# A change to a kernel

A Trainium2 kernel in Tile. Each change is traced through the code before it is run; then its result is given, and at the end why.

## The inputs

From the reference program:

~~~python
D_MODEL = 1024
BATCH = 1
SEQ = 512
DEPTH = 2
N_META = 16
HEAD_DIM = 64
D_MIX = D_MODEL
GROUP_W = D_MIX // 4
N_HEADS = GROUP_W // HEAD_DIM
D_FF = 4 * D_MODEL
RET_CHUNK = 64
GLA_CHUNK = 16
ROPE_BASE = 10000.0
RWKV_DECAY_RANK = 64
RWKV_A_RANK = 64
RWKV_V_RANK = 32
RWKV_G_RANK = 160
S5_CH = 16
S5_GROUPS = GROUP_W // S5_CH
S5_STATE = 64
NORM_EPS = 1e-6
RWKV_LN_EPS = 64e-5
RET_COLS = 4 * GROUP_W
HGRN_COLS = 4 * GROUP_W
RWKV_SPLITS = (GROUP_W, GROUP_W, GROUP_W, RWKV_DECAY_RANK, RWKV_A_RANK, RWKV_G_RANK)
RWKV_COLS = sum(RWKV_SPLITS)
S5_COLS = GROUP_W
N_IN = RET_COLS + HGRN_COLS + RWKV_COLS + S5_COLS
kernel_name = 'hybrid_parallel_heads_ret_hgrn2_rwkv7_s5'
_first_inputs = setup_inputs
_narrow_inputs = setup_inputs
~~~

The reference program's inputs, by name, type and shape:

~~~text
x: float32 [1, 512, 1024]
meta_tokens: float32 [16, 1024]
norm_mix_g: float32 [2, 1024]
w_in: float32 [2, 1024, 3360]
hgrn_lb_logits: float32 [2, 256]
hgrn_norm_g: float32 [2, 64]
rwkv_mu: float32 [2, 1056]
rwkv_w0: float32 [2, 256]
rwkv_w_up: float32 [2, 64, 256]
rwkv_a0: float32 [2, 256]
rwkv_a_up: float32 [2, 64, 256]
rwkv_g_up: float32 [2, 160, 256]
rwkv_k_k: float32 [2, 256]
rwkv_k_a: float32 [2, 256]
rwkv_r_k: float32 [2, 4, 64]
rwkv_ln_w: float32 [2, 256]
rwkv_ln_b: float32 [2, 256]
rwkv_v0: float32 [1, 256]
rwkv_v_down: float32 [1, 256, 32]
rwkv_v_up: float32 [1, 32, 256]
s5_a_re: float32 [2, 16, 64]
s5_a_im: float32 [2, 16, 64]
s5_log_dt: float32 [2, 16]
s5_b_re: float32 [2, 16, 64, 16]
s5_b_im: float32 [2, 16, 64, 16]
s5_c_re: float32 [2, 16, 16, 64]
s5_c_im: float32 [2, 16, 16, 64]
s5_d: float32 [2, 256]
s5_glu_w: float32 [2, 256, 256]
s5_glu_b: float32 [2, 256]
w_out: float32 [2, 1024, 1024]
norm_ffn_g: float32 [2, 1024]
w_ffn_up: float32 [2, 1024, 4096]
w_ffn_down: float32 [2, 4096, 1024]
norm_f_g: float32 [1024]
~~~

## The kernel

This version passes the check below. Parts that the changes do not touch are left out, as marked.

~~~python
import math, contextlib, numpy as np
import concourse.bass as bass
import concourse.tile as tile
from concourse import mybir
F32=mybir.dt.float32; F32R=mybir.dt.float32r; U8=mybir.dt.uint8; I32=mybir.dt.int32
AF=mybir.ActivationFunctionType; ALU=mybir.AluOpType
T=528; NM=16; PADT=48; TP=576
def consts():
    c={}
    c['ident']=np.eye(128,dtype=np.float32)
    c['onesb']=np.kron(np.eye(2),np.ones((64,64))).astype(np.float32)
    s=np.arange(64)
    rho=(s[:,None]<=s[None,:]); al=(s[:,None]<s[None,:])
    c['gmask']=np.tile(np.concatenate([rho,al],1),(2,1)).astype(np.float32)
    m1=(s[:,None]//32==s[None,:]//32)&(s[:,None]%32<16)&(s[None,:]%32>=16)
    c['m1']=np.tile(m1,(2,1)).astype(np.float32)
    rows=np.arange(12)
    c['dmask']=np.repeat((rows[:,None]//4==np.arange(3)[None,:]),64,1).astype(np.float32)
    f=np.arange(128); w=np.arange(64)
    c['hmask']=np.stack([(f[:,None]//(2*m)==w[None,:]//m)&((f[:,None]//m)%2==0) for m in (1,2,4,8,16,32)],1).astype(np.float32)
    c['causal']=(f[:,None]<=f[None,:]).astype(np.float32)
    half=32
# ... lines 23 to 29 left out
    c['cs']=np.stack([cs,sn],1).astype(f32)
    g=np.ones((128,3,8)); e=np.ones((128,3,8))
    for si,(t0,C,L) in enumerate(LSEGS):
        for u in range(2*C):
            for h in range(2):
                p=-(t0+L*(u%C)+np.arange(L)+1.0)*lg[2*(u//C)+h]
                g[:L,si,2*u+h]=np.exp(p); e[:L,si,2*u+h]=64e-6*np.exp(2*p)
    c['gtab']=g.astype(f32); c['etab']=e.astype(f32)
    c['ind']=np.stack([((rows[:,None]%4)//2==a)&(rows[:,None]%2==f[None,:]//64) for a in range(2)],1).astype(np.float32)
    return c
SEGS=((0,3),(3,6),(6,9))
C05=float(np.float32(math.exp(-0.5)))
class Env:
    pass
import heapq, collections
STEP=1; WARM=6500.0; LEAST=3200.0; SWITCH=.092; KEEP=1.5; WCOLS=256; WCOST=.112; WSAFE=.4; FLB=2; NPRE=3; TURNS=10; NPS=[3,3,1,1]
class _Engine:
    def __init__(s,eng,name,sched): s.eng=eng; s.name=name; s.sched=sched
    def __getattr__(s,op):
        f=getattr(s.eng,op)
        def g(*a,**k): s.sched.record(s.name,op,f,a,k)
        return g
class _Op:
    __slots__=("e","op","f","a","k","deps","pre","cost","succ","ready","cols","nbytes","chain","label","pri","order","mode","at")
TICK=10.24/3
def _box(x):
    sh=x.tensor.shape; st=[1]*len(sh)
    for i in range(len(sh)-2,-1,-1): st[i]=st[i+1]*sh[i+1]
    o=x.offset; dims=[(s,n) for s,n in x.ap if n>1 and s]
    hi=o+sum(s*(n-1) for s,n in dims)
    lo=[]; r=o
    for s in st: lo.append(r//s); r%=s
    up=list(lo)
    for s,n in dims:
        d=next((i for i in range(len(st)) if s%st[i]==0 and sh[i]>1),None)
        if d is None or up[d]+s//st[d]*(n-1)>=sh[d]: return (o,hi,None)
        up[d]+=s//st[d]*(n-1)
    return (o,hi,tuple(zip(lo,up)))
def _meet(a,b):
    if a[0]>b[1] or b[0]>a[1]: return False
    if a[2] is None or b[2] is None: return True
    return all(p<=w and v<=q for (p,q),(v,w) in zip(a[2],b[2]))
def _within(a,b):
    if a==b: return True
    if a[2] is None or b[2] is None: return False
    return all(v<=p and q<=w for (p,q),(v,w) in zip(a[2],b[2]))
class Sched:
    def __init__(s,tc):
        s.tc=tc; nc=s.nc=tc.nc
        s.clk={n:.57 for n in ("tensor","vector","scalar","gpsimd","sync")}; s.queue=(.57,0.0); s.recent=[]; s.tiling=(None,None); s.bank={}; s.tag={}; s.idle=None
        s.prev={}; s.tags={}; s.psum=set(); s.done={}; s.label=''; s.pri=None; s.after=set()
        s.start()
        for n in s.clk: setattr(s,n,_Engine(getattr(nc,n),n,s))
    def __getattr__(s,n): return getattr(s.nc,n)
    def start(s): s.ops=[]; s.wr={}; s.rd={}; s.users={}; s.first={}
    def tile(s,pool,pn,shape,dt,name,tag,bufs,psum=False):
        x=pool.tile(shape,dt,name=name,tag=tag,bufs=bufs)
        n=x.tensor.name
        if psum: s.psum.add(n); s.bank[n]=x; s.tag[n]=tag
        s.tags.setdefault((pn,tag),(bufs,[]))[1].append(n)
        return x
    def record(s,e,op,f,a,k):
        o=_Op(); o.e=e; o.op=op; o.mode=o.at=None; o.f=f; o.a=a; o.k=k; o.succ=[]; o.cols=o.nbytes=0; o.ready=0.0; o.chain=None; o.label=s.label; o.pri=s.pri
        if s.pri is not None: s.pri+=1
        out=k["out"] if "out" in k else a[0]
        ins=[x for x in list(a)+list(k.values()) if hasattr(x,"tensor") and x is not out]
        n=1
        for d in out.shape[1:]: n*=d
        price(o,out,ins,n)
        i=len(s.ops); deps=set()
        if op=="matmul":
            t=(out.tensor.name,out.offset)
            if k.get("start"): s.first[t]=i
            else: o.chain=s.first.get(t)
        if op=="matmul" and not k.get("start") or op=="copy_predicated": ins.append(out)
        for x,w in [(y,0) for y in ins]+[(out,1)]:
            t=x.tensor.name
            b=(0,1<<40,((0,1<<40),)) if t in s.psum else _box(x)
            W=s.wr.setdefault(t,[]); R=s.rd.setdefault(t,[])
            for c,j in W:
                if j!=i and _meet(b,c): deps.add(j)
            if w:
                for c,j in R:
                    if j!=i and _meet(b,c): deps.add(j)
                s.wr[t]=[(c,j) for c,j in W if not _within(c,b)]+[(b,i)]
                s.rd[t]=[(c,j) for c,j in R if j==i or not _within(c,b)]
            else: R.append((b,i))
            u=s.users.setdefault(t,[])
            if not u or u[-1]!=i: u.append(i)
            o.ready=max(o.ready,s.done.get(t,0.0))
        o.deps=deps; o.order=s.after-deps; s.ops.append(o)
    def run(s,key,back=False):
        ops=s.ops; N=len(ops)
        clk={e:0.0 for e in s.clk} if back else dict(s.clk); hw,dma=(0.0,0.0) if back else s.queue; mode,place=s.tiling; recent=collections.deque(s.recent); act=sum(x for _,x in recent); idle=[0]*N
        ready={e:[] for e in clk}; late={e:[] for e in clk}
        left=[len(o.succ if back else o.pre) for o in ops]; at=[0.0 if back else o.ready for o in ops]; T=[0.0]*N; Z=[0.0]*N
        push=heapq.heappush; pop=heapq.heappop
        for i,o in enumerate(ops):
            if not left[i]: push(late[o.e],(at[i],i))
        for _ in ops:
            t=1e18
            for x in clk:
                p=late[x]; r=ready[x]
                while p and p[0][0]<=clk[x]:
                    i=pop(p)[1]; push(r,(key[i],i))
                u=clk[x] if r else p[0][0] if p else 1e18
                if u<t: t=u; e=x
            p=late[e]; r=ready[e]
            while p and p[0][0]<=t:
                i=pop(p)[1]; push(r,(key[i],i))
            if e!="tensor" or back: i=pop(r)[1]; o=ops[i]; c=o.cost
            else:
                x=r[0]
                if ops[x[1]].mode!=mode:
                    y=min((y for y in r if y[0]<x[0]+KEEP and ops[y[1]].mode==mode),default=None)
                    if y is not None: x=y
                if x is r[0]: pop(r)
                else: r.remove(x); heapq.heapify(r)
                i=x[1]; o=ops[i]; c=o.cost
                if s.idle is not None:
                    p=clk[e]; n=0
                    while n<32:
                        while recent and recent[0][0]<p-TICK: act-=recent.popleft()[1]
                        if p+WCOST<=t:
                            if act<WARM: recent.append((p,WCOLS)); act+=WCOLS; n+=1
                            p+=WCOST
                            continue
                        while recent and recent[0][0]<t-TICK: act-=recent.popleft()[1]
                        if act>=LEAST: break
                        recent.append((t,WCOLS)); act+=WCOLS; n+=1; t+=WCOST; p=t
                    idle[i]=n
                    if n: mode=(128,128)
                if o.mode!=mode: c+=SWITCH
                elif o.at is not None and o.at!=place: c=c/2+.006
                mode=o.mode; place=o.at
                recent.append((t,o.cols)); act+=o.cols
            T[i]=t
            if o.nbytes:
                clk[e]=t+.06
                if back: hw=max(hw,t)+max(o.cost,o.nbytes/360e3); z=hw+.65
                else: hw=max(hw,t)+o.cost; z=dma=max(dma,hw+(.784 if e=="scalar" else .65))+o.nbytes/360e3
            else:
                z=clk[e]=t+c
            Z[i]=z
            for j,l in (o.pre if back else o.succ):
                if z+l>at[j]: at[j]=z+l
                left[j]-=1
                if not left[j]: push(late[ops[j].e],(at[j],j))
        return T,Z,(clk,(hw,dma),(mode,place),list(recent),idle)
    def flush(s,turns=0):
        ops=s.ops
        last={}
        for (pn,tag),(bufs,names) in s.tags.items(): last.setdefault(pn,[]).extend(names[-bufs:])
        for (pn,tag),(bufs,names) in s.tags.items():
            for q,t in enumerate(names):
                if t not in s.users: continue
                if q>=bufs: before=[names[q-bufs]]
                else: before=last.get(pn-1,[]) if isinstance(pn,int) else []
                mine=set(s.users[t]); old=set(i for x in before for i in s.users.get(x,[])); at=max([s.done.get(x,0.0) for x in before],default=0.0)
                for i in s.users[t]:
                    if not ops[i].deps&mine: ops[i].deps|=old; ops[i].ready=max(ops[i].ready,at)
        for o in ops: o.pre=[(j,lat(ops[j],o)) for j in o.deps]+[(j,-1e9) for j in o.order]
        for i,o in enumerate(ops):
            for j,l in o.pre: ops[j].succ.append((i,l))
        chain=lambda x: [o.pri-1e9 if o.pri is not None else x[i if o.chain is None else o.chain] for i,o in enumerate(ops)]
        best=None; key=list(range(len(ops)))
        def attempt(key,n):
            nonlocal best
            for it in range(n):
                if it: key=chain([-z for z in s.run([-z for z in Z],True)[1]])
                T,Z,state=s.run(key); m=max(Z)
                if best is None or m<max(best[1]): best=T,Z,state
        attempt(key,1)
        if turns:
            best=None; attempt(chain([-z for z in s.run([-z for z in s.run(key)[1]],True)[1]]),turns)
        T,Z,(s.clk,s.queue,s.tiling,s.recent,idle)=best
        for t in s.users: s.done[t]=max(Z[i] for i in s.users[t])
        for k,i in s.keep_warm(T,idle):
            if k is None: o=ops[i]; e=o.e; x=o.f(*o.a,**o.k)
            else: e="tensor"; x=s.nc.tensor.matmul(s.bank[k][:,:WCOLS],s.idle[:,:128],s.idle[:,:WCOLS],start=True,stop=True)
            if e in s.prev: s.tc.add_manual_dep(x.ins,s.prev[e].ins.name,mybir.DependencyInfo(mybir.DependencyClass.NoSync,mybir.DependencyReason.DATA),reason="order")
            s.prev[e]=x
        s.start()
    def keep_warm(s,T,idle):
        ops=s.ops; order=sorted((t,i) for i,t in enumerate(T))
        first={}
        for t,i in order:
            o=ops[i]
            if o.e=="tensor":
                n=(o.k["out"] if "out" in o.k else o.a[0]).tensor.name
                if n not in first: first[n]=t
        free={}
        for (pn,tag),(bufs,names) in s.tags.items():
            if names[0] not in s.psum: continue
            for q,n in enumerate(names):
                if n in first:
                    old=names[q-bufs] if q>=bufs else None
                    free[n]=0.0 if old is None else s.done.get(old,0.0)
        by={}
        for n in free: by.setdefault(s.tag[n],[]).append((first[n],n))
        for x in by.values(): x.sort()
        out=[]; at=dict.fromkeys(by,0)
        for t,i in order:
            if idle[i]:
                for g,x in by.items():
                    while at[g]<len(x) and x[at[g]][0]<t: at[g]+=1
                f,n=min(((free[x[at[g]][1]],x[at[g]][1]) for g,x in by.items() if at[g]<len(x)),default=(1e9,None))
                p=t-WCOST*idle[i]
                for _ in range(idle[i]):
                    if f+WSAFE<=p: out.append((n,i))
                    p+=WCOST
            out.append((None,i))
        return out
AFTER={"vector":.07,"scalar":.05,"tensor":.165,"gpsimd":.0}
WAIT={"vector":.034,"scalar":.035,"tensor":.054,"gpsimd":.079,"sync":.02}
def lat(p,c):
    if p.nbytes: return .92
    if p.e=="tensor" and c.e=="tensor": return 0.0
    return AFTER[p.e]+(.104 if p.e==c.e=="vector" else .092 if p.e==c.e=="scalar" else WAIT[c.e])
def price(o,out,ins,n):
    e=o.e; op=o.op; d=lambda x: math.prod(x.shape[1:])
    if op=="dma_start":
        flat=all(all(p[0]==q[0]*q[1] for p,q in zip(x.ap[1:],x.ap[2:])) for x in (out,ins[0]))
        o.nbytes=4*n*out.shape[0]; o.cost=.457 if flat or out.shape[0]<64 and out.space!=ins[0].space else .63; return
    if e=="tensor":
        up=lambda x: 32 if x<=32 else 64 if x<=64 else 128
        start=lambda x: x.offset//math.prod(x.tensor.shape[1:])
        K=ins[0].shape[0]; M=out.shape[0]; o.mode=(up(K),up(M)); o.at=(start(ins[0]),start(out)) if min(o.mode)<128 else None
        w=.0045+M/1200.0
        if op=="transpose": o.cols=n*K/128.0; o.cost=w
        elif ins[0].dtype==F32R: o.cols=n*K/128.0; o.cost=max(w,n/2250.0+.004)
        else: o.cols=2*n*K/128.0; o.cost=max(2*w,n/600.0+.003)
        return
    ps=any(str(x.space).endswith(bass.MemoryType.PSUM) for x in ins)
    n=max([n]+[d(x) for x in ins])
    if e=="vector":
        if op=="tensor_tensor_scan": o.cost=.06+n*.00213
        elif op=="copy_predicated": o.cost=.06+n*.00143
        elif op=="reciprocal": o.cost=.11+n*.0063
        elif op in ("tensor_scalar","tensor_copy"): o.cost=.115+n*(.00104 if ps else .0006)
        else: o.cost=.135+n*.00103 if ps else .1+n*.00112
    elif e=="scalar": o.cost=.14+n*.00084+.06*(len(ins)>1)
    elif op=="memset": o.cost=.06+n*.00083
    elif o.k.get("op")==ALU.pow: o.cost=.19+.2035*n
    elif op=="tensor_copy": o.cost=.4+n*.00065
    else: o.cost=.37+n*(.00157 if o.k.get("op")==ALU.subtract else .00205)
def c4(x):
    return x.rearrange("p a (c t) -> p a c t",t=64)
def fl2(x):
    return x.rearrange("p u t -> p (u t)")
def fl(x):
    return x.rearrange("p a c t -> p a (c t)")
def head_rsqrt(E,tag,sq,k,nm,mx,t,u):
# ... lines 283 to 285 left out
    for c in range(k):
        for a in range(2):
            nc.tensor.matmul(p[:,c,a],sq[:,a,64*c:64*c+64],E.onesb[:,0::64],start=True,stop=True)
    nc.vector.tensor_scalar(out=t,in0=p.rearrange("p c a h -> p (c a h)"),scalar1=mx,scalar2=None,op0=ALU.max)
    nc.gpsimd.tensor_tensor(out=t,in0=t,in1=E.mhalf[0:64,0:4*k],op=ALU.pow)
    yield
# ... lines 292 to 296 left out
    for a in range(2):
        q=E.ps([128,64*k],f"hq{a}"+nm,tag)
        nc.tensor.matmul(q,E.ind[:4*k,a],u.rearrange("p c t -> p (c t)"),start=True,stop=True)
        r.append(q)
    return r
def tm_norm(E,po,P,eps,nm,center,tg,scale=1.0/64):
# ... lines 303 to 319 left out
def back(E,tag,xs,pt,n,nm):
    t=E.ps([128,n],f"bk{pt}{tag}{nm}",tag)
    for e,P,x in xs:
        E.nc.tensor.transpose(t[:,e:e+P],x[:P,128*pt:128*pt+128],E.ident[:P,:P])
    return t
LSEGS=((0,1,16),(16,2,128),(272,2,128))
def units(x,L):
    return x.rearrange("p a (c t) -> p (a c) t",t=L)
def tmajor(E,tag,src,L,nm):
    U=src.shape[1]
    p=E.ps([L,U,128],"tm"+nm,tag)
    for u in range(U): E.nc.tensor.transpose(p[:,u],src[:,u],E.ident)
    return p
def lin_attn(E,tag,sg,si,AT,Q,K,v,ds,tot,S,scale,eps,tk,tx,ty):
# ... lines 334 to 338 left out
    xf=x.rearrange("p u h d -> p (u h) d")
    if ds is not None:
        nc.gpsimd.tensor_tensor(out=xf,in0=v.rearrange("p u (h d) -> p (u h) d",h=2),in1=ds.unsqueeze(2).to_broadcast([L,2*U,64]),op=ALU.mult)
    yield
    p=E.ps([128,U,64],"kv"+sg,tag)
    for u in range(U):
        if si==2 and u%2: continue
        for hp in range(2):
            q=slice(64*hp,64*hp+64)
            mm(p[q,u],kt[:,u,q],v[:,u,q],start=True,stop=True)
    pv=p.rearrange("p (a c) d -> p a c d",a=2)
    for hp in range(2):
        q=slice(64*hp,64*hp+64)
        if si==0: nc.scalar.copy(S[q,0,:,hp],pv[q,:,0])
        else:
            for c in range(2 if si==1 else 1):
                if tot is None: TT(out=S[q,i0+c+1,:,hp],in0=S[q,i0+c,:,hp],in1=pv[q,:,c],op=ALU.add)
                else:
                    for a in range(2):
# ... lines 358 to 363 left out
    pf=po.rearrange("p u h d -> p (u h) d")
    if ds is None: nc.scalar.copy(xf,pf)
    else: TT(out=xf,in0=pf,in1=xf,op=ALU.add)
    vv=E.sb([128,2*U],"nv"+sg,"nv"+sg[0],1)[:L]
# ... lines 368 to 376 left out
def gated(E,tag,sg,si,x,g,out):
    nc=E.nc
    t0,C,L=LSEGS[si]; U=2*C
    g_,gz=g
    nc.scalar.activation(g_,gz,AF.Tanh,scale=0.5)
    nc.vector.scalar_tensor_tensor(out=g_,in0=g_,scalar=1.0,in1=gz,op0=ALU.add,op1=ALU.mult)
    p=E.ps([128,2,C*L],"bk"+sg,tag)
    for u in range(U): nc.tensor.transpose(p[:,u//C,L*(u%C):L*(u%C)+L],x[:,u].rearrange("p h d -> p (h d)"),E.ident[:L,:L])
    for a in range(2): out(a,t0,C*L,p[:,a],g_[:,a])
    yield
def states(E,tag,sg,S,k):
    if S is None:
        S=E.sb([128,k+1,2,64],f"S{sg}",tag)
        E.nc.gpsimd.memset(S[:,0],0.0)
    else: E.nc.scalar.copy(S[:,0],S[:,k])
    return S
def hgrn(E,load,par,out,layer,tag="hg"):
    nc=E.nc
    TT=nc.vector.tensor_tensor; STT=nc.vector.scalar_tensor_tensor; TS=nc.vector.tensor_scalar; ACT=nc.scalar.activation
    mm=nc.tensor.matmul
    S=E.sb([128,4,2,2,64],f"Sh{layer}","Sh"); nc.gpsimd.memset(S,0.0)
    A={}; Bd={}
# ... lines 399 to 401 left out
    for si,(t0,C,L) in enumerate(LSEGS):
# ... lines 403 to 406 left out
        Q=load("q",si,"h0"); f_=load("f",si,"h1"); v=load("i",si,"h2")
# ... lines 408 to 414 left out
        F=f_
# ... lines 416 to 418 left out
        QK=st("QK","h4")
        nc.gpsimd.tensor_tensor(out=QK,in0=Q,in1=K,op=ALU.mult)
        TT(out=Q,in0=Q,in1=F,op=ALU.mult)
        AT=A[L]; B=Bd[L]
# ... lines 423 to 425 left out
        def bd(m):
            for hp in range(2):
                q=slice(64*hp,64*hp+64)
                nc.scalar.copy(B[q,:,hp].rearrange("p u (b t) -> p u b t",t=m),Qu.rearrange("p u (b z t) -> p u b z t",z=2,t=m)[q,:,:,1])
# ... lines 430 to 432 left out
        while m<L:
            half=m==64; R=64 if half else L; nb=L//(2*m)
            if li: bd(m); yield
            P=E.ps([R,2*U,L//2],f"lv{m}{sg}",tag)
# ... lines 437 to 442 left out
            N=2*n//(2*m)
# ... lines 444 to 457 left out
        def fin(si=si,sg=sg,x=x,n=n):
            yield
            g=(E.sb([128,2,n],"g"+sg,"h1"),load("g",si,"h3"))
            yield from gated(E,tag,sg,si,x,g,lambda a,t0,w,o,g: out(a,t0,w,o,par['ng'],g))
        if si==0: first=fin()
        else:
            if si==1: yield from first
            yield from fin()
def ret(E,load,cs,out,layer,tag="mx"):
    nc=E.nc
    TT=nc.vector.tensor_tensor; STT=nc.vector.scalar_tensor_tensor; ACT=nc.scalar.activation
    mm=nc.tensor.matmul
    S=E.sb([128,4,2,2,64],f"Sr{layer}","s6"); nc.gpsimd.memset(S,0.0)
    for si,(t0,C,L) in enumerate(LSEGS):
# ... lines 472 to 478 left out
        for nm,ta,tb_ in (("q","s1","s2"),("k","s3","s10")):
            qk.append((load(nm,si,ta),load(nm+"s",si,tb_)))
        yield
        vt=E.sb([128,U,128],"tv"+sg,"s8")[:L]
# ... lines 483 to 487 left out
        Q,K=units(qk[0][0],L),units(qk[1][0],L)
        AT=E.sb([L,U,2,L],"AT"+sg,"s5")
        yield
        for u in range(U):
            P=[E.ps([L,L],f"rs{hp}{u}{sg}",tag) for hp in range(2)]
# ... lines 493 to 500 left out
def rwkv(E,load,par,wts,out,layer,vfirst,tag="rw"):
    nc=E.nc
    TT=nc.vector.tensor_tensor; STT=nc.vector.scalar_tensor_tensor; TS=nc.vector.tensor_scalar; ACT=nc.scalar.activation
    mm=nc.tensor.matmul; V=nc.vector
    c3=lambda x:x.rearrange("p a (c t) -> p (a c) t",t=64)
    def dims(i):
        c0,c1=SEGS[i]
        k=c1-c0; sg=f"L{layer}c{c0}"
        def st(shape,nm,tg=None,bufs=1): return E.sb(shape,f"{nm}_{sg}",tg or "R"+nm,bufs)
        return c0,k,64*k,64*c0,sg,4*k,2*k,st
    at=dict(early=0,rest=0,main=0,fin=0); X_={}; Y_={}
    def early():
        for sn in range(len(SEGS)):
# ... lines 514 to 537 left out
            W=st([128,2*k,65],"W")
# ... lines 539 to 549 left out
    def main():
        Zs=None
        for sn in range(len(SEGS)):
# ... lines 553 to 559 left out
            wl=st([128,2*k,1],"wl"); nc.gpsimd.tensor_copy(wl,W[:,:,64:65])
            for hp,q in enumerate(ha):
                STT(out=rv[q,:,1+hp,:],in0=c3(kk)[q],scalar=-1.0,in1=W[q,:,0:64],op0=ALU.mult,op1=ALU.mult)
                TT(out=bv[q,:,hp,:],in0=c3(aa)[q],in1=Wi[q],op=ALU.mult)
            TT(out=rav[:,:,:,0,:],in0=c4(r),in1=W[:,:,1:65].rearrange("p (a c) t -> p a c t",a=2),op=ALU.mult)
            TT(out=kx,in0=kx,in1=g_,op=ALU.mult)
            for hp,q in enumerate(ha): TT(out=bv[q,:,1-hp,:],in0=c3(kx)[q],in1=Wi[q],op=ALU.mult)
            yield
            Gm=st([128,k,4,128],"Gm")
            Gh=Gm.rearrange("p c (a h) t -> p c a h t",h=2)
            Gf=Gm.rearrange("p c h t -> p (c h) t")
            for pt in range(2):
                G=[E.ps([128,k,128],f"G{hp}{pt}{sg}",tag) for hp in range(2)]
# ... lines 573 to 578 left out
            sa=E.scr[layer][c0//3]; sd=E.sd
            for hp,q in enumerate(ha): nc.sync.dma_start(sa[:,hp::2],Gf[q,hp::2,64:128])
            X=st([4*nb,16,16],"X")
            for b in range(4):
# ... lines 583 to 588 left out
            if layer>0:
# ... lines 590 to 604 left out
                TT(out=zv,in0=vf,in1=zv,op=ALU.add)
            for hp,q in enumerate(ha): nc.scalar.copy(rv[q,:,2-hp,:],c3(zv)[q])
            bo=st([128,2,n],"bo")
            for p in range(2):
# ... lines 609 to 657 left out
            A1=st([128,H,64],"A1"); X1=st([128,H,64],"X1"); E2=st([128,H,64],"E2")
            for hp,q in enumerate(ha):
                TT(out=A1[q],in0=Gf[q,hp::2,64:128],in1=E.m1[q].unsqueeze(1).to_broadcast([64,H,64]),op=ALU.mult)
            yield
            Uu=st([128,H,64],"Uu","Rbkp"); Tat=st([128,H,64],"Tat")
            def each(nm,w,x,y):
                px=E.ps([128,H,w],nm+sg,tag)
                for j in range(nb): mm(px[ha[j%2],j//2],x(ha[j%2],j),y(ha[j%2],j//2),start=True,stop=True)
                return px
            nc.scalar.copy(X1,each("px",64,lambda q,j: A1[q,j//2],lambda q,j: Dm[q,j]))
            yield
            DX=st([128,H,32],"DX","Ru"); lo=[slice(64*hp,64*hp+32) for hp in range(2)]; hi=[slice(64*hp+32,64*hp+64) for hp in range(2)]
# ... lines 670 to 687 left out
            for c in range(k):
                S=E.ps([128,2,64],f"S{c}{sg}",tag)
                for pt in range(2):
                    for q in ha: mm(S[q,pt],Tat[q,2*c+pt],Zs[q,c,pt],start=True,stop=True)
                for hp,q in enumerate(ha): TT(out=tav[q,c,:,64*hp:64*hp+64],in0=S[q],in1=Uu[q,2*c:2*c+2],op=ALU.add)
                yield
                zp=E.ps([128,2,64],f"zp{c}{sg}",tag)
# ... lines 695 to 708 left out
                if r0 or c==k-1:
                    P=r0+64
                    xs.append((64*(c+1)-P,P,tm_norm(E,[x[:P] for x in po],P,64e-5,f"rw{c}{sg}",True,tag)))
                yield
            Y_[sn]=(xs,bo); at["main"]=sn+1
    def fin():
        for sn in range(len(SEGS)):
            nc.label=f'rf{sn}'
            c0,k,n,o0,sg,nb,H,st=dims(sn)
# ... lines 718 to 736 left out
def dve_exp(nc,out,x,w):
    V=nc.vector
    k,r,ki=w
    V.tensor_scalar(out=r,in0=x,scalar1=-87.0,scalar2=88.0,op0=ALU.max,op1=ALU.min)
    V.tensor_scalar(out=k,in0=r,scalar1=LOG2E,scalar2=12582912.0,op0=ALU.mult,op1=ALU.add)
    V.tensor_scalar(out=k,in0=k,scalar1=12582912.0,scalar2=None,op0=ALU.subtract)
# ... lines 743 to 751 left out
def dve_sincos(nc,s,c,x,w):
    V=nc.vector
# ... lines 754 to 756 left out
    P=2*math.pi
# ... lines 758 to 775 left out
def cmul(V,or_,oi,ar,ai,br,bi,t):
    V[0].tensor_tensor(out=or_,in0=ar,in1=br,op=ALU.mult)
    V[0].tensor_tensor(out=t[0],in0=ai,in1=bi,op=ALU.mult)
    V[1].tensor_tensor(out=oi,in0=ar,in1=bi,op=ALU.mult)
    V[1].tensor_tensor(out=t[1],in0=ai,in1=br,op=ALU.mult)
    V[0].tensor_tensor(out=or_,in0=or_,in1=t[0],op=ALU.subtract)
    V[1].tensor_tensor(out=oi,in0=oi,in1=t[1],op=ALU.add)
NCH=132
def s5_small(E,sb,lre,lim,ldt):
    nc=E.nc; V=nc.vector
    def st(nm,dt=F32): return sb([128,16],"s5"+nm,"s5"+nm,1,dt)
    TT=lambda o,a,b,op: V.tensor_tensor(out=o,in0=a,in1=b,op=op)
# ... lines 788 to 803 left out
    for j in range(9):
        c2,s2=(ph,mag) if j==0 else (st(f"c2{j}"),st(f"s2{j}"))
        V.scalar_tensor_tensor(out=s2,in0=s,scalar=2.0,in1=c,op0=ALU.mult,op1=ALU.mult)
        TT(c2,c,c,ALU.mult); TT(t0,s,s,ALU.mult); TT(c2,c2,t0,ALU.subtract)
        us.append((c2,s2)); c,s=c2,s2
    return dict(a=(ar,ai),z=(zr,zi),m4=m4,u4=us[2:])
HG=4
MATS=(("CT",[128,2,4,2,64],"s5"),("WN",[128,2,4,2,64],"s6"),("M1",[128,4,2,64],"s7"),("P",[128,2,4,132],"s8"))
def s5_mats(E,sb,sm,bc,l,hf,tag="mx"):
# ... lines 813 to 815 left out
    def st(nm,sh,tg): return sb(sh,nm+sg,tg)
    sh=[128,HG,16]
    tm_=st("tm",[128,2,HG,16],"s0"); t=(tm_[:,0],tm_[:,1])
    W=[st("Wr",[128,HG,7,16],"s1"),st("Wi",[128,HG,7,16],"s2")]
    for x in W: G.memset(x[:,:,4:],0.0)
    br,bi,cr,ci=[bc[:,i,bs] for i in range(4)]
    B=lambda x: x[:,sl].unsqueeze(2).to_broadcast(sh)
# ... lines 823 to 832 left out
    C=[st("Cr",[128,HG,4,16],"s3"),st("Ci",[128,HG,4,16],"s10")]
# ... lines 834 to 838 left out
    CT=st("CT",[128,2,HG,2,64],"s5"); WN=st("WN",[128,2,HG,2,64],"s6"); M1=st("M1",[128,HG,2,64],"s7")
# ... lines 840 to 858 left out
    H=st("H",[64,HG,2,16],"s11"); nc.scalar.copy(H.rearrange("p g a c -> p g (a c)"),p)
# ... lines 860 to 864 left out
    P=st("P",[128,2,HG,NCH],"s8")
    G.memset(P[:,0,:,0:1],1.0); G.memset(P[:,1,:,0:1],0.0)
    tb=st("tb",[128,2,HG,64],"s11")
    b=1; j=0
    while b<NCH:
        w=min(b,NCH-b)
        u=[x[:,sl].unsqueeze(2).to_broadcast([128,HG,w]) for x in sm['u4'][j]]
        cmul(M_,P[:,0,:,b:b+w],P[:,1,:,b:b+w],P[:,0,:,:w],P[:,1,:,:w],u[0],u[1],[tb[:,0,:,:w],tb[:,1,:,:w]])
# ... lines 873 to 875 left out
def s5(E,sm,bc,par,wts,out,l,mats=None,tag="mx"):
    nc=E.nc; V=nc.vector; mm=nc.tensor.matmul; ACT=nc.scalar.activation; G=nc.gpsimd
    TT=V.tensor_tensor; STT=V.scalar_tensor_tensor
    du=E.s5d[l]
    for hf in range(2):
        sg=f"s{l}{hf}"; nc.label=f"s5{hf}"
        sl=slice(8*l+HG*hf,8*l+HG*hf+HG); bs=slice(HG*hf,HG*hf+HG)
        def st(nm,sh,tg): return E.sb(sh,nm+sg,tg)
        if mats is None: CT,WN,M1,P=yield from s5_mats(E,E.sb,sm,bc,l,hf)
        else:
            CT,WN,M1,P=[st(nm,sh,tg) for nm,sh,tg in MATS]
            for x,y in zip((CT,WN,M1,P),mats[hf]): nc.sync.dma_start(x,y)
        yield
        U=st("U",[128,HG,NCH],"s10")
# ... lines 890 to 893 left out
        M=lambda x,gt: x[:,gt].rearrange("p a c -> p (a c)")
        I=[st("Ir",[128,HG,NCH],"s11"),st("Ii",[128,HG,NCH],"s12")]
# ... lines 896 to 902 left out
        J=[st("Jr",[128,HG,NCH],"s1"),st("Ji",[128,HG,NCH],"s2")]; t=st("tt",[128,HG,NCH],"s3")
# ... lines 904 to 910 left out
        Y=I
# ... lines 912 to 914 left out
        X=[st("Xr",[128,HG,NCH+1],"s1"),st("Xi",[128,HG,NCH+1],"s2")]
# ... lines 916 to 958 left out
D=1024; KT=8; FF=4096
_PCOLS={}
def _layout():
    off=0
    for l in range(2):
        for nm,w in (("nmg",8),("nfg",8),("mu",9),("w0",2),("a0",2),("k_k",2),("k_a",2),("r_k",2),("ln_w",2),("ln_b",2),("v0",2),("lbl",2),("ng",1),("d",2),("glub",2)):
            _PCOLS[nm,l]=(off,w); off+=w
    _PCOLS["fg",0]=(off,8); off+=8
    return off
NPAR=_layout()
def _pack_params(I,np):
    P=np.zeros((128,NPAR),np.float32)
    cols=lambda v:v.reshape(-1,128).T
    def put(nm,l,a):
        o,w=_PCOLS[nm,l]; P[:a.shape[0],o:o+a.shape[1]]=a
    for l in range(2):
# ... lines 975 to 981 left out
        put("ng",l,np.tile(I['hgrn_norm_g'][l],2).reshape(128,1))
    put("fg",0,cols(I['norm_f_g']))
    return P
_CC={}
def _pack_consts(np):
    c=consts(); off=0; parts=[]
    for nm in c:
        if nm=="cs": continue
        a=c[nm]; w=int(np.prod(a.shape[1:]))
        _CC[nm]=(off,a.shape); off+=w
        b=np.zeros((128,w),np.float32); b[:a.shape[0]]=a.reshape(a.shape[0],w)
        parts.append(b)
    return np.ascontiguousarray(np.concatenate(parts,1))
def _inputs(I,np):
    I={k:np.asarray(v) for k,v in I.items()}
    A={}
# ... lines 998 to 1022 left out
    A['s5b']=bc.reshape(128,4,2,128).transpose(2,0,1,3).reshape(2,128,512)
    return {k:np.ascontiguousarray(v) for k,v in A.items()}
PROJ="wa k r v s hq hf hi g0 g1 rq rk rv hg rg".split()
WORD=[[[int(z) for z in x] for x in y.split()] for y in "6 02 4,6 02 4".split(",")]
FIRST=3
def _tiles():
    at=dict(wa=2816,k=2304,v=2560,r=2048,g0=2944,s=3104,hq=1024,hf=1280,hi=1536,hg=1792,rq=0,rk=256,rv=512,rg=768)
    return [at[n]+128*i for n in PROJ if n!="g1" for i in range(1 if n in ("wa","g0") else 2)]
HALF=((0,272),(272,528))
RWP=dict(wa=(6,1,128),k=(2,2,128),v=(4,2,128),r=(0,2,128),g0=(7,1,128),g1=(8,1,32))
def build(tc,A,o_ap):
    nc=Sched(tc)
    V=nc.vector; ACT=nc.scalar.activation; mm=nc.tensor.matmul
    TT=V.tensor_tensor; STT=V.scalar_tensor_tensor; TS=V.tensor_scalar
    E=Env(); E.nc=nc
    with tc.tile_pool(name="kp",bufs=1) as kp, tc.tile_pool(name="ps",bufs=1,space=bass.MemoryType.PSUM) as pp:
        np_=[0]; nps=dict(zip(("hv","rw","hg","mx"),NPS))
        def ps(shape,nm,tag):
            t=nc.tile(pp,'ps',[128,512],F32,nm,tag,nps[tag],True)
            n=1
            for s in shape[1:]: n*=s
            v=t[:shape[0],:n]
            if len(shape)==3: v=v.rearrange("p (a b) -> p a b",a=shape[1])
            if len(shape)==4: v=v.rearrange("p (a b c) -> p a b c",a=shape[1],b=shape[2])
            return v
        E.ps=ps
        def keep(shape,nm,tag=None,bufs=1,dt=F32): return nc.tile(kp,'kp',shape,dt,nm,tag or nm,bufs)
        def pooled(pool):
            np_[0]+=1; q=np_[0]; return lambda shape,nm,tag,bufs=1,dt=F32: nc.tile(pool,q,shape,dt,nm,tag,bufs)
        class Weights:
            def __init__(s,jobs,n):
                s.p=[(src[:,4*i:4*i+4],m) for src,m in jobs for i in range(src.shape[1]//4)]
                s.at_={}; s.raw={}; s.hl={}; s.at=0; s.n=0
                for j in range(n): s.load(j)
            def load(s,j):
                if j<len(s.p):
                    src,m=s.p[j]
                    s.at_[j]=len(nc.ops); s.raw[j]=keep([128,4,m],f"wr{j}","wraw",3)
                    nc.sync.dma_start(s.raw[j],src)
            def ahead(s):
                j=s.n; s.n+=1
                if j<len(s.p):
                    m=s.p[j][1]; raw=s.raw.pop(j)
                    if j<len(s.p)-8: hi=keep([128,4,m],f"wh{j}","whi",3,F32R); lo=keep([128,4,m],f"wl{j}","wlo",3,F32R)
                    else: hi,lo=[x[:,:4*m].rearrange("p (a m) -> p a m",a=4) for x in pair(f"w{j}","x")]
                    ACT(hi,raw,AF.Copy)
                    V.tensor_tensor(out=lo,in0=raw,in1=hi.bitcast(F32),op=ALU.subtract)
                    s.hl[j]=(hi,lo)
                    if j: s.load(j+2)
            def take(s,n=2):
                while s.n<s.at+3: s.ahead()
                j=s.at; s.at+=n
                return j
        def heavy(w,xs,n0,n1,nm,m=128,order=range(8),step=STEP,last=False):
            q=ps([m,n1-n0],"p"+nm,"hv")
            order=list(order)
            for i,k in enumerate(order):
                if w+i//4>=WS.n: WS.ahead()
                xh,xl=xs[k]; hi,lo=WS.hl[w+k//4]; j=k%4
                mm(q,hi[:,j],xh[:,n0:n1],start=i==0,stop=False)
                mm(q,hi[:,j],xl[:,n0:n1],start=False,stop=False)
                mm(q,lo[:,j],xh[:,n0:n1],start=False,stop=i==len(order)-1)
                if last and i%4==3: WS.hl.pop(w+i//4); WS.ahead()
                if step and i%step==step-1: yield
            return q
        def part(w,i,xs,ks,n0,n1,nm,last):
            q=ps([128,n1-n0],"p"+nm,"hv")
            for j,k0 in enumerate(ks):
                hi,lo=WS.hl[w+j]
                for k in range(2):
                    xh,xl=xs[k0+k]; c=2*k+i
                    mm(q,hi[:,c],xh[:,n0:n1],start=j+k==0,stop=False)
                    mm(q,hi[:,c],xl[:,n0:n1],start=False,stop=False)
                    mm(q,lo[:,c],xh[:,n0:n1],start=False,stop=j+1==len(ks) and k==1)
                    if last and k==1: WS.hl.pop(w+j); WS.ahead()
            return q
        def together(*g):
            g=[[x,None,''] for x in g]
            while g:
                for x in list(g):
                    while x[1] is None or x[1]():
                        nc.label=x[2]
                        try: x[1]=next(x[0])
                        except StopIteration: g.remove(x); break
                        x[2]=nc.label
        def now(g):
            while True:
                try: next(g)
                except StopIteration as e: return e.value
        def split(src,hi,lo,scale=None,eng=None):
            if scale is None:
                ACT(hi,src,AF.Copy)
                (eng or V).tensor_tensor(out=lo,in0=src,in1=hi.bitcast(F32),op=ALU.subtract)
            else:
                ACT(hi,src,AF.Copy,scale=scale)
                STT(out=lo,in0=src,scalar=scale,in1=hi.bitcast(F32),op0=ALU.mult,op1=ALU.subtract)
        def pair(nm,tag,pool=None):
            return tuple(nc.tile(pool or kp,'p'+tag,[128,T],F32R,f"x{s}{nm}",tag+s,8) for s in "hl")
        class Stat:
            def __init__(s,nm,sb,t0=0,t1=T):
                s.nm=nm; s.acc=None; s.sb=sb; s.n=0; s.t0=t0; s.w=t1-t0
                s.bs=88 if s.w==T else 128; s.nb=s.w//s.bs; s.tg="" if s.w>256 else str(t0)
            def add(s,x):
                q=s.sb([128,s.w],f"sq{s.nm}",f"sq{s.tg}",2); s.n+=1
                if s.nm=="n0" and s.n%2==0: nc.gpsimd.tensor_tensor(out=q,in0=x,in1=x,op=ALU.mult)
                else: ACT(q,x,AF.Square)
                if s.acc is None: s.acc=q
                else:
                    a=s.sb([128,s.w],f"sa{s.nm}",f"sa{s.tg}",2)
                    TT(out=a,in0=s.acc,in1=q,op=ALU.add); s.acc=a
# ... lines 1133 to 1150 left out
        def pc(nm,l):
            o,w=_PCOLS[nm,l]; return par[:,o:o+w]
# ... lines 1153 to 1155 left out
        E.scr=[[nc.dram_tensor(f"sa{l}{i}",[64,12,64],F32,kind="Internal").ap() for i in range(3)] for l in range(2)]
        E.sd=nc.dram_tensor("sd",[2,12,64,64],F32,kind="Internal").ap()
        E.s5d=[[nc.dram_tensor(f"s5d{l}{i}",[256,4,NCH],F32,kind="Internal").ap() for i in range(2)] for l in range(2)]
        E.zd=[]
        for l in range(2):
            d={}
            for nm,m,w in [("wa",128,1),("k",128,2),("v",128,2),("r",128,2),("g0",128,1),("g1",32,1)]+[("h"+c,128,2) for c in "qfig"]+[("r"+c,128,2) for c in ("q","k","v","g","qs","ks")]:
                d[nm]=nc.dram_tensor(f"zd{nm}{l}",[m,w,T],F32,kind="Internal").ap()
# ... lines 1164 to 1172 left out
        hD=nc.dram_tensor("hD",[D,T],F32,kind="Internal").ap()
        X=[]
        with tc.tile_pool(name="ip",bufs=1) as ip:
# ... lines 1176 to 1196 left out
        def drv(nm,l,src,a,b):
            o,w=_PCOLS[src,l]
            t=keep([128,w],f"{nm}{l}"); TS(out=t,in0=par[:,o:o+w],scalar1=a,scalar2=b,op0=ALU.mult,op1=ALU.add)
            return t
# ... lines 1201 to 1228 left out
        for l in range(2):
            O=[None]*KT
            with contextlib.ExitStack() as es:
                mps=contextlib.ExitStack()
                mp=mps.enter_context(tc.tile_pool(name=f"mp{l}",bufs=1))
# ... lines 1234 to 1238 left out
                def zs(w,nm):
                    zn[0]+=1
                    return early([128,w],nm,f"hh{zn[0]%2}")
                def proj(dst,m=128,perm=False):
                    w=WS.take()
                    for (n0,n1) in HALF:
                        p=yield from heavy(w,X,n0,n1,f"i{l}_{w}_{m}_{n0}",m,last=n0>0)
                        if perm:
                            TT(out=dst[:,:,n0//4:n1//4],in0=p.rearrange("p (n s) -> p s n",s=4),in1=rstd[:m,n0:n1].rearrange("p (n s) -> p s n",s=4),op=ALU.mult)
                        else:
                            if l==0 and w<2*NPRE: nc.scalar.copy(dst[:,n0:n1],p); p=dst[:,n0:n1]
                            V.tensor_tensor(out=dst[:,n0:n1],in0=p,in1=rstd[:m,n0:n1],op=ALU.mult)
# ... lines 1251 to 1253 left out
                def shifted(nm,a,mi,m=128):
                    t=zs(1+T,f"zs{l}{mi}")
                    nc.gpsimd.memset(t[:m,0:1],0.0)
                    yield from proj(t[:m,1:],m)
                    d=early([128,T],f"zl{l}{mi}","hh2")
                    ACT(d[:m],t[:m,:T],AF.Copy,scale=rp[l]['mu'][:m,mi:mi+1])
                    STT(out=d[:m],in0=t[:m,1:],scalar=rp[l]['omu'][:m,mi:mi+1],in1=d[:m],op0=ALU.mult,op1=ALU.add)
                    nc.sync.dma_start(zd[nm][:,a],d[:m])
                def loader(zd_,pre):
                    def load(nm,c0,tg,two=1,m=128):
                        k=3; n=64*k; o0=64*c0
                        t=sb([m,2,k,64] if two else [m,n],f"{pre}{nm}{l}c{c0}",tg)
                        v=fl(t) if two else t
                        lead=max(PADT-o0,0)
                        if lead: nc.gpsimd.memset(v[:,:,:lead] if two else v[:,:lead],0.0)
                        src=zd_[nm][:,:,o0+lead-PADT:o0+n-PADT]
                        nc.sync.dma_start(v[:,:,lead:] if two else v[:,lead:],src if two else src[:,0])
                        return t
                    return load
                def lload(pre):
                    def load(nm,si,tg):
                        t0,C,L=LSEGS[si]
                        t=sb([128,2,C*L],f"{pre}{nm}z{l}c{si}",tg)
                        nc.sync.dma_start(t,zd[pre+nm][:,:,t0:t0+C*L])
                        return t
                    return load
                def seg(o0,n):
                    a=max(PADT-o0,0)
                    return a, o0+a-PADT, n-a
                def odst(kt):
                    if O[kt] is None: O[kt]=pair(f"o{l}{kt}","x")
                    return O[kt]
                OF={}; sn=[0]
                EARLY={4:336,5:336,2:272,3:272}
                def stage(kt,t0,w):
                    if t0>=EARLY.get(kt,0):
                        sn[0]+=1
                        return sb([128,256],f"of{l}s{sn[0]}",f"ofr{kt//2}")[:,:w]
                    if kt not in OF: OF[kt]=early([128,T],f"of{l}{kt}",f"hh{kt+2}")
                    return OF[kt][:,t0:t0+w]
                def put(kt,f,t0,w):
                    def do():
                        oh,ol=odst(kt)
                        split(f,oh[:,t0:t0+w],ol[:,t0:t0+w],eng=nc.gpsimd)
                    do()
                def out_rw(pt,o0,n,s2,pg):
                    a,t0,w=seg(o0,n)
                    f=stage(4+pt,t0,w)
                    TT(out=f,in0=s2[:,a:a+w],in1=pg[:,a:a+w],op=ALU.mult)
                    put(4+pt,f,t0,w)
                def mk_out(k0):
                    def out_m(pt,t0,w,o,sc,g):
                        f=stage(k0+pt,t0,w)
                        STT(out=f,in0=o,scalar=sc,in1=g,op0=ALU.mult,op1=ALU.mult)
                        put(k0+pt,f,t0,w)
                    return out_m
                def out_s5(pt,q,y):
                    STT(out=q,in0=q,scalar=1.0,in1=y,op0=ALU.add,op1=ALU.mult)
                    v=q.rearrange("p (t n) -> p t n",t=4)
                    oh,ol=odst(6+pt)
                    oh=oh.rearrange("p (n t) -> p t n",t=4); ol=ol.rearrange("p (n t) -> p t n",t=4)
                    ACT(oh,v,AF.Copy,scale=.25)
                    STT(out=ol,in0=v,scalar=.25,in1=oh.bitcast(F32),op0=ALU.mult,op1=ALU.subtract)
                done=set()
                def g_proj(names):
                    for nm in names:
# ... lines 1320 to 1334 left out
                        done.add(nm)
                def ld(pre): return loader({k[len(pre):]:v for k,v in zd.items() if k.startswith(pre)},pre)
                def s5_all():
                    bc=None
                    if l==0:
                        bc=early([128,4,8,16],f"bc{l}","hh3"); nc.after={WS.at_[14]}; nc.sync.dma_start(bc,A['s5b'][l].rearrange("p (i g c) -> p i g c",i=4,g=8)); nc.after=set()
                    wts['glu']=A['glu'][l]
                    yield from s5(E,E.sm5,bc,sp[l],wts,out_s5,l,E.s5m if l else None)
                    done.add("S5")
# ... lines 1344 to 1359 left out
                def wout(g,each=None):
                    nc.label=f'wo{g[0]}'
                    for u in range(4):
                        w=WS.take(len(g))
                        for i in range(2):
                            m=2*u+i
                            for (n0,n1) in halves:
                                p=part(w,i,O,g,n0,n1,f"o{l}_{g[0]}_{m}_{n0}",last=i==1 and n1==T)
                                TT(out=h[m][:,n0:n1],in0=p,in1=h[m][:,n0:n1],op=ALU.add)
                            if each: each(m)
                for g in WORD[l][:-1]: wout(g)
                mps.close()
                fp=es.enter_context(tc.tile_pool(name=f"fp{l}",bufs=1))
# ... lines 1373 to 1375 left out
                def x2(m):
                    X2.append(pair(f"f{l}{m}","y",fp))
                    split(h[m][:,t0:],X2[m][0][:,t0:],X2[m][1][:,t0:],scale=pc("nfg",l)[:,m:m+1])
                    st2.add(h[m][:,t0:])
                wout(WORD[l][-1],x2)
                r2=st2.rstd(squared=True)
                def mats1():
                    bc=sb([128,4,8,16],"bc1","bc"); nc.sync.dma_start(bc,A['s5b'][1].rearrange("p (i g c) -> p i g c",i=4,g=8))
                    E.s5m=[]
                    for hf in range(2):
                        ts=yield from s5_mats(E,sb,E.sm5,bc,1,hf)
                        d=[nc.dram_tensor(f"s5m{nm}{hf}",sh,F32,kind="Internal").ap() for nm,sh,tg in MATS]
                        for x,y in zip(d,ts): nc.sync.dma_start(x,y)
                        E.s5m.append(d)
                side=mats1() if l==0 else iter(())
                def final(i):
                    n0,n1=ends[i]
                    rstd=st3[i].rstd(r=sb([128,T],f"rl{i}","rl",2))
                    for k in range(0,KT,2):
                        t_=sb([128,2,n1-n0],f"out{k}{i}","out",4)
                        for j in range(2):
                            STT(out=t_[:,j],in0=h[k+j][:,n0:n1],scalar=pc("fg",0)[:,k+j:k+j+1],in1=rstd[:,n0:n1],op0=ALU.mult,op1=ALU.mult)
                        nc.sync.dma_start(o_ap[128*k:128*k+256,n0-NM:n1-NM].rearrange("(a p) t -> p a t",a=2),t_)
# ... lines 1399 to 1401 left out
                for b in range(4):
# ... lines 1403 to 1417 left out
                    G=[[(m,halves)] for m in range(KT)]
# ... lines 1419 to 1441 left out
                X=Xn
                if l:
                    nc.flush()
def kernel(**inputs):
# ... lines 1446 to 1450 left out
    A=_inputs(inputs,_np)
    nc=_bacc.Bacc("TRN2",target_bir_lowering=False,num_devices=1)
    arrays={}; aps={}
    for n,a in A.items():
        arrays[f"in_{n}"]=a
        aps[n]=nc.dram_tensor(f"in_{n}",a.shape,_mybir.dt.from_np(a.dtype),kind="ExternalInput").ap()
    o=nc.dram_tensor("out_0",(D,T-NM),_mybir.dt.float32,kind="ExternalOutput").ap()
# ... lines 1458 to 1463 left out
~~~

## The check

Each version is built for the chip and then run in the instruction-level simulator with its race detector on. The run must end, and the outputs must be finite and agree with the reference within bounds. A version can fail by a data race, a semaphore race, a deadlock, NaN or inf, wrong values, a read of memory that it has not written, or a refusal by the build. The simulator fills memory that was never written with NaN and refuses most reads of bytes that still belong to an earlier tile. Tile gives a tile its slot at its first write; tiles of one tag take their slots in the order in which the code first writes them, while other ready work may be reordered; a deadlock over slots is found when the kernel is built.

## Change 1, to the kernel above

~~~diff
--- before.py
+++ after.py
@@ -42,7 +42,7 @@
 class Env:
     pass
 import heapq, collections
-STEP=1; WARM=6500.0; LEAST=3200.0; SWITCH=.092; KEEP=1.5; WCOLS=256; WCOST=.112; WSAFE=.4; FLB=2; NPRE=3; TURNS=10; NPS=[3,3,1,1]
+STEP=1; WARM=6500.0; LEAST=3500.0; SWITCH=.1; DRAIN=.05; KEEP=3.0; WCOLS=256; WCOST=.112; WSAFE=.4; FLB=2; NPRE=3; TURNS=10; NPS=[3,3,1,1]
 class _Engine:
     def __init__(s,eng,name,sched): s.eng=eng; s.name=name; s.sched=sched
     def __getattr__(s,op):
@@ -143,24 +143,27 @@
                 if ops[x[1]].mode!=mode:
                     y=min((y for y in r if y[0]<x[0]+KEEP and ops[y[1]].mode==mode),default=None)
                     if y is not None: x=y
+                o=ops[x[1]]
+                if o.at is not None and o.mode==mode and o.at==place:
+                    y=min((y for y in r if y[0]<x[0]+KEEP and ops[y[1]].mode==mode and ops[y[1]].at!=place),default=None)
+                    if y is not None: x=y
                 if x is r[0]: pop(r)
                 else: r.remove(x); heapq.heapify(r)
                 i=x[1]; o=ops[i]; c=o.cost
+                if o.mode!=mode: c+=SWITCH+(DRAIN if place is not None else 0.0)
                 if s.idle is not None:
-                    p=clk[e]; n=0
+                    p=clk[e]; n=0; w=WCOLS*max(o.mode[0],64)/128.0; d=WCOST if o.at is None else WCOST/2+.002
                     while n<32:
                         while recent and recent[0][0]<p-TICK: act-=recent.popleft()[1]
-                        if p+WCOST<=t:
-                            if act<WARM: recent.append((p,WCOLS)); act+=WCOLS; n+=1
-                            p+=WCOST
+                        if p+d<=t:
+                            if act<WARM: recent.append((p,w)); act+=w; n+=1
+                            p+=d
                             continue
                         while recent and recent[0][0]<t-TICK: act-=recent.popleft()[1]
                         if act>=LEAST: break
-                        recent.append((t,WCOLS)); act+=WCOLS; n+=1; t+=WCOST; p=t
+                        recent.append((t,w)); act+=w; n+=1; t+=d; p=t
                     idle[i]=n
-                    if n: mode=(128,128)
-                if o.mode!=mode: c+=SWITCH
-                elif o.at is not None and o.at!=place: c=c/2+.006
+                if o.mode==mode and o.at is not None and o.at!=place: c=c/2+.006
                 mode=o.mode; place=o.at
                 recent.append((t,o.cols)); act+=o.cols
             T[i]=t
@@ -206,7 +209,9 @@
         for t in s.users: s.done[t]=max(Z[i] for i in s.users[t])
         for k,i in s.keep_warm(T,idle):
             if k is None: o=ops[i]; e=o.e; x=o.f(*o.a,**o.k)
-            else: e="tensor"; x=s.nc.tensor.matmul(s.bank[k][:,:WCOLS],s.idle[:,:128],s.idle[:,:WCOLS],start=True,stop=True)
+            else:
+                K,M,p,q=i; e="tensor"
+                x=s.nc.tensor.matmul(s.bank[k][q:q+M,:WCOLS],s.idle[p:p+K,:M],s.idle[p:p+K,:WCOLS],start=True,stop=True)
             if e in s.prev: s.tc.add_manual_dep(x.ins,s.prev[e].ins.name,mybir.DependencyInfo(mybir.DependencyClass.NoSync,mybir.DependencyReason.DATA),reason="order")
             s.prev[e]=x
         s.start()
@@ -218,26 +223,23 @@
             if o.e=="tensor":
                 n=(o.k["out"] if "out" in o.k else o.a[0]).tensor.name
                 if n not in first: first[n]=t
-        free={}
-        for (pn,tag),(bufs,names) in s.tags.items():
-            if names[0] not in s.psum: continue
-            for q,n in enumerate(names):
-                if n in first:
-                    old=names[q-bufs] if q>=bufs else None
-                    free[n]=0.0 if old is None else s.done.get(old,0.0)
-        by={}
-        for n in free: by.setdefault(s.tag[n],[]).append((first[n],n))
-        for x in by.values(): x.sort()
-        out=[]; at=dict.fromkeys(by,0)
+        bufs,names=next(x for (pn,tag),x in s.tags.items() if tag=="hv" and x[1][0] in s.psum)
+        banks=[]
+        for q,n in enumerate(names):
+            if n in first: banks.append((first[n],0.0 if q<bufs else s.done.get(names[q-bufs],0.0),n,q%bufs))
+        banks.sort()
+        out=[]; at=0
         for t,i in order:
             if idle[i]:
-                for g,x in by.items():
-                    while at[g]<len(x) and x[at[g]][0]<t: at[g]+=1
-                f,n=min(((free[x[at[g]][1]],x[at[g]][1]) for g,x in by.items() if at[g]<len(x)),default=(1e9,None))
-                p=t-WCOST*idle[i]
-                for _ in range(idle[i]):
-                    if f+WSAFE<=p: out.append((n,i))
-                    p+=WCOST
+                while at<len(banks) and banks[at][0]<t: at+=1
+                K,M=[max(x,64) for x in ops[i].mode]; d=WCOST if K==M==128 else WCOST/2+.002; p=t-d*idle[i]
+                x=banks[at:at+bufs]; x=x[:1] if K==128 else [y for r in (0,1) for y in x if y[3]==r]
+                if K==64 and len(x)<2: x=[]
+                for j in range(idle[i]):
+                    if x:
+                        _,f,n,_=x[j%len(x)]
+                        if f+WSAFE<=p: out.append((n,(K,M,K*(j%len(x)),M*(j//len(x)%(128//M)))))
+                    p+=d
             out.append((None,i))
         return out
 AFTER={"vector":.07,"scalar":.05,"tensor":.165,"gpsimd":.0}
~~~

### Trace

1. The hunks, in order.
- Constants: `LEAST` 3200 to 3500, `SWITCH` .092 to .1, new `DRAIN`, `KEEP` 1.5 to 3.0. These feed the cost model only.
- `run`: a second pick prefers a ready tensor op of the same mode with another `at`. Filler counts use `w` and `d`, and `if n: mode=(128,128)` is removed. This touches `T`, `idle` and so the issue order.
- `flush`: the filler matmul writes `s.bank[k][q:q+M,:WCOLS]` from `s.idle[p:p+K,:M]` and `s.idle[p:p+K,:WCOLS]`.
- `keep_warm`: filler banks come only from tag "hv" (`bufs`=3), and each filler carries (K, M, row start, column start).

2. Does the new pick break a dependency? `y` is taken from `r`, which holds only ops with `left` at zero, so every entry of `o.pre` was already scheduled. An op enters `late` at `at[j]`=z+l, so data consumers have `T` no earlier than their producers' `Z`, and the sort in `keep_warm` keeps that order. PSUM tiles use the whole-tile box `(0,1<<40,...)`, so writes into one PSUM tile keep program order. Two accumulation groups in one bank therefore interleave exactly as the code wrote them.

3. Does the new pick place two row tiles in one bank at once? It deliberately alternates `at`. The Trainium skill, "PSUM — Partial Sum Buffer", says writes from different row tiles into one bank and quadrant collide. The pick can only choose among ready ops. Of one PSUM tile at most one write is ready, because each write depends on the previous one. So each pick chooses between writes of distinct tiles. Printed same-tile cases, `mm(p[q,u],kt[:,u,q],...)`, `mm(px[ha[j%2],j//2],...)` and `mm(S[q,pt],Tat[q,..],..)`, keep their order and write partitions 0-63 and 64-127, different quadrants.

4. The bank list by hand. `names` are hv tiles in creation order, slot index `q%3`. They are written by `heavy` and `part` in the printed lines. `banks` is sorted on first tensor write time. `at` advances past every tile with `first < t`, so `banks[at:at+3]` are the next three tiles not yet really written. `names` persists over flushes, but `n in first` drops tiles of earlier flushes.

5. Modes. `up` gives 32, 64 or 128, and `max(x,64)` gives K, M in {64,128}.
- K=128, M=128: `x[:1]`, tuple (128,128,0,0), the old filler.
- K=128, M=64: `len(x)`=1, p=0, q=64*(j%2). j=0 writes partitions 0-63, j=1 writes 64-127. These are column tiles with one row range.
- K=64, M=128: x holds the residue 0 tile, then the residue 1 tile. p=64*(j%2), q=0. j=0 uses rows 0-63 into bank A, j=1 rows 64-127 into bank B.
- K=64, M=64: j=0 (p0,q0,A), j=1 (p64,q0,B), j=2 (p0,q64,A), j=3 (p64,q64,B), repeating up to j=31.
Slices stay within 128 partitions and 256 of 512 columns, and starts are 0 or 64. If the sorted window held two tiles of one residue, `len(x)` could be 3 and p=128 would overrun. Three consecutive q values give each residue once, so this needs first writes out of creation order, taken up in step 7.

6. Row tiles and banks among fillers. Where each window holds each residue at most once, residue 0 tiles get rows from 0 and residue 1 tiles rows from 64 in K=64 mode, so one tile then never receives two 64-row tiles. A 64-row filler may be followed in the same tile by a 128-row filler or by the first real `heavy` matmul, whose tiling mode differs and whose rows overlap the filler's. The skill's measured collision concerns different row tiles of one tiling mode. For overlapping rows across a mode switch the Trainium skill, "TensorE: Matmul & The Clock Gate", says matmuls start and end in program order. That order is the support here, and it leaves a small risk.

7. Slot order. A filler can be a tile's first write, and Tile gives the slot there. Suppose the window is q=4,5,6 (residues 1,2,0). Then x=[6,4]. Tile 5 gets no filler, so tile 6 can be first written before tile 5, and j=0 writes 6 before 4. The scheduler's model assumes tile 6 takes the slot of tile 3, tile 4 that of tile 1, tile 5 that of tile 2. Tile instead hands slots out in first-write order. Does that deadlock?
- The filler on 6 is emitted only if `f+WSAFE<=p`, where f=`done[names[3]]`, so every user of tile 3 ended before p in the model and is emitted earlier in program order.
- Tiles up to 3 have `first < t`. Tiles 1 and 2 are evacuated by the ScalarE copy or vector op that follows their group, and these come before tile 3's in the printed `proj` and `wout` loops. Even if tile 2 is still live, tile 3 is finished, so after the filler the live set is at most {1 or 2, 6, ...}.
- Counting generally: each tile n is first written, by filler or real matmul, only after all users of n−3 precede it in the emitted order (the filler by the `f` test, the real write by `ops[i].deps|=old` in `flush`). So each residue class has at most one live tile at any point of the program, three in all, equal to `bufs`.
A free slot thus exists at each first write, and its release depends only on instructions emitted earlier. Per-engine chains follow the same emitted order, so no cycle forms. The same chain n−3 before n means a window with two tiles of one residue needs tile n+3 first written before n+1 or n+2. The printed hv groups consume weights in sequence through three-slot `whi`/`wlo` tags and run in creation order; interleaved hv users in left-out lines are not visible.

8. The physical bank may differ from `q%3`. Tiles A and B are both live until their real groups are read, so they hold two distinct slots and distinct banks. A new tile entering a freed slot waits on the release of the earlier tile, which depends on all its accessors, including fillers.

9. Values. Each filler precedes the tile's first real write, since `first>=t` and fillers are emitted before op i. `heavy` and `part` open with `start=i==0` and `start=j+k==0`, which clears the written bits over the quadrants written and overwrites. Readers take only `t[:m,:n]`, all rewritten. With fillers confined to hv, the other tags see none.

10. Reads of `s.idle`. The old filler read `[:,:128]` and `[:,:256]` on all partitions. The new slices are subsets of those bytes. The lines that create `s.idle` are left out; lhsT and rhs share start partition p, as the tile position needs.

11. Space is unchanged: no tile is added. `DRAIN` is defined, and `place` exists before use.

12. Weighing. No certain fault was found. The riskiest new access is the 64-row filler written into an hv tile ahead of its turn. The test `f+WSAFE<=p` bounds live tiles to three, and `K*(j%len(x))` ties each row tile to its own bank. Remaining possible faults are a slot deadlock from the changed order and a bank conflict flagged between a 64-row filler and the next write of that tile. The forecast is a pass.

Verdict before the run: it passes the check (chance of passing: 69 in 100).

### Result

The version passed the check.

## Why change 1 passed

A near version failed with a data race:

~~~text
PsumBankConflict: PSUM bank conflict (core 0): PE WRITE(pi0_38_128_272_324) and the earlier PE WRITE(pi0_38_128_272_324) both use PSUM bank 1, partitions 0-31, and nothing orders them: the earlier instruction is PE instruction #1333 and engine PE is only synchronized with PE instructions through #1316. PSUM collision: two Tensor Engine matmuls from different row tiles (stationary operands at SBUF partitions 0 and 64, tiling mode 64x128) write the same PSUM bank quadrant (partitions 0-127 and 0-127) without ordering. The PE array runs different row tiles of one tiling mode concurrently; on trn2 this is NRT error 1004 (PSUM_COLLISION) at 4 or more fp32 columns per matmul and silently wrong sum [cut]
~~~

From that version to this one (the hunks that bear on the fault; one other is left out):

~~~diff
--- before.py
+++ after.py
@@ -211,5 +211,5 @@
             if k is None: o=ops[i]; e=o.e; x=o.f(*o.a,**o.k)
             else:
-                K,M=i[0]; e="tensor"; p=K*(i[1]%(128//K)); q=M*(i[1]%(128//M))
+                K,M,p,q=i; e="tensor"
                 x=s.nc.tensor.matmul(s.bank[k][q:q+M,:WCOLS],s.idle[p:p+K,:M],s.idle[p:p+K,:WCOLS],start=True,stop=True)
             if e in s.prev: s.tc.add_manual_dep(x.ins,s.prev[e].ins.name,mybir.DependencyInfo(mybir.DependencyClass.NoSync,mybir.DependencyReason.DATA),reason="order")
@@ -224,23 +224,20 @@
                 n=(o.k["out"] if "out" in o.k else o.a[0]).tensor.name
                 if n not in first: first[n]=t
-        free={}
-        for (pn,tag),(bufs,names) in s.tags.items():
-            if names[0] not in s.psum: continue
-            for q,n in enumerate(names):
-                if n in first:
-                    old=names[q-bufs] if q>=bufs else None
-                    free[n]=0.0 if old is None else s.done.get(old,0.0)
-        by={}
-        for n in free: by.setdefault(s.tag[n],[]).append((first[n],n))
-        for x in by.values(): x.sort()
-        out=[]; at=dict.fromkeys(by,0)
+        bufs,names=next(x for (pn,tag),x in s.tags.items() if tag=="hv" and x[1][0] in s.psum)
+        banks=[]
+        for q,n in enumerate(names):
+            if n in first: banks.append((first[n],0.0 if q<bufs else s.done.get(names[q-bufs],0.0),n,q%bufs))
+        banks.sort()
+        out=[]; at=0
         for t,i in order:
             if idle[i]:
-                for g,x in by.items():
-                    while at[g]<len(x) and x[at[g]][0]<t: at[g]+=1
-                f,n=min(((free[x[at[g]][1]],x[at[g]][1]) for g,x in by.items() if at[g]<len(x)),default=(1e9,None))
-                m=ops[i].mode; d=WCOST if ops[i].at is None else WCOST/2+.002; p=t-d*idle[i]; m=(max(m[0],64),max(m[1],64))
+                while at<len(banks) and banks[at][0]<t: at+=1
+                K,M=[max(x,64) for x in ops[i].mode]; d=WCOST if K==M==128 else WCOST/2+.002; p=t-d*idle[i]
+                x=banks[at:at+bufs]; x=x[:1] if K==128 else [y for r in (0,1) for y in x if y[3]==r]
+                if K==64 and len(x)<2: x=[]
                 for j in range(idle[i]):
-                    if f+WSAFE<=p: out.append((n,(m,j)))
+                    if x:
+                        _,f,n,_=x[j%len(x)]
+                        if f+WSAFE<=p: out.append((n,(K,M,K*(j%len(x)),M*(j//len(x)%(128//M)))))
                     p+=d
             out.append((None,i))
~~~

The exposed access is the 64-row filler matmul. The rule, given alike by the message and by the Trainium skill, "PSUM — Partial Sum Buffer": different row tiles of one tiling mode run concurrently and must not write one bank and quadrant unordered. `add_manual_dep` with `NoSync` gives queue order only.

The near version chose one tile `n` for all fillers of a gap and set `p=K*(i[1]%(128//K))`, `q=M*(i[1]%(128//M))`. For K=64, M=128, j=0 gives p=0 and j=1 gives p=64, both with q=0, so both write partitions 0-127 of one bank, 256 columns wide. That matches "SBUF partitions 0 and 64, tiling mode 64x128". The tile `pi0_38_128_272_324` is an `hv` tile of `heavy`, whose real matmuls take `hi[:,j]` and `lo[:,j]` over all 128 partitions and so never run in a 64-row mode; the pair is two fillers.

Here one index, `j%len(x)`, picks both the tile `x[j%len(x)]` and the row start `K*(j%len(x))`. With `y[3]==r` for r in (0,1), residue 0 tiles get row 0 and residue 1 tiles row 64, in every 64-row gap whose window holds each residue at most once. `if K==64 and len(x)<2: x=[]` drops fillers when no pair exists. Each tile is `[128,512]` fp32, one 2 KiB bank, and two live tiles hold two slots. A run on the chip: not run.

The trace in hindsight. The run contradicted no step, but two statements were too narrow. Step 1 said the constants feed the cost model only, yet `KEEP` also decides which ready tensor op is picked and `LEAST` how many fillers are issued. Step 7 said a window with two tiles of one residue needs tile n+3 first written before n+1 or n+2; first writes in the order n+1, n, n+2, n+3 also give the window n, n+2, n+3. Steps 5 and 6 decided it: they ran K=64, M=128 by hand and tied each row start to its own tile, the point where the near version failed. The pass settles, for this schedule in the simulator, the slot deadlock of step 7, the overrun at p=128 of step 5, and the 64-row filler followed by a 128-row write in step 6. That last case rested on program order and was not run on the chip. Step 7 rested on left-out `hv` users, step 10 on the left-out creation of `s.idle`.

To carry over. When filler or warm-up matmuls are changed to 64-row tiles that alternate their start partition, list (row start, PSUM tile, output partitions) per trip for each tiling mode. Check that two row starts of one tiling mode never meet in one bank and quadrant with only queue order between them.
